# Pooling, dense MLP, state-space layer and top-two expert MLP trunk

A Trainium2 kernel in Tile, and a series of changes to it. Each change is traced through the code, then its result is given.

The kernel carries 256 tokens in `xs` through a pooling mixer, a dense MLP, a state-space layer and eight experts, and adds each result to `xs`. `Stream` loads weight chunks by DMA into tiles of tag `u`, splits each into a `hi` and a `lo` part on ScalarE and VectorE, and counts the 17 slots of `unit` and later the 5 of `unit2` itself. TensorE multiplies the parts into PSUM tiles of tags `a` and `b`; expert products sit in `tc.If` blocks that choose between a long and a short list. `gather` picks each expert's tokens from `hnh` and `hnl` with one-hot matmuls, and `scatter` adds the outputs back. A last block, `tc.If(more > 0)`, handles experts with more than 128 tokens; Tile derives all waits from the tiles' readers and writers.

## The inputs

The reference program's inputs, by name, type and shape:

~~~text
x: float32 [1, 256, 1024]
pool_norm_w: float32 [1, 1024]
pool_w: float32 [1, 4, 256, 256]
pool_scale: float32 [1, 1024]
dense_norm_w: float32 [1, 1024]
dense_w_gate: float32 [1, 1024, 2816]
dense_w_up: float32 [1, 1024, 2816]
dense_w_down: float32 [1, 2816, 1024]
ssd_norm_w: float32 [1, 1024]
ssd_w_in: float32 [1, 1024, 6176]
ssd_conv_w: float32 [1, 4, 4096]
ssd_conv_b: float32 [1, 4096]
ssd_dt_bias: float32 [1, 32]
ssd_a_log: float32 [1, 32]
ssd_d: float32 [1, 32]
ssd_gate_norm_w: float32 [1, 2048]
ssd_w_out: float32 [1, 2048, 1024]
moe_norm_w: float32 [1, 1024]
moe_w_router: float32 [1, 1024, 8]
moe_w_gate: float32 [1, 8, 1024, 3584]
moe_w_up: float32 [1, 8, 1024, 3584]
moe_w_down: float32 [1, 8, 3584, 1024]
final_norm_w: float32 [1024]
~~~

## The kernel

This version passes the check below. Parts that the changes do not touch are left out, as marked.

~~~python
from contextlib import ExitStack
import concourse.bass as bass
import concourse.tile as tile
from concourse import mybir
from concourse._compat import with_exitstack
F32 = mybir.dt.float32
F32R = mybir.dt.float32r
BF16 = mybir.dt.bfloat16
I32 = mybir.dt.int32
AF = mybir.ActivationFunctionType
ALU = mybir.AluOpType
AX = mybir.AxisListType
P = 128
D = 1024
T = 256
WINDOWS = (2, 4, 8, 16)
NFD = 11
NPAIR = 4
NE = 8
NFB = 7
NEG = -1e30
C_PN, C_GN, C_CB, C_CW, C_DTB, C_AL, C_MN, C_RT = 0, 8, 24, 56, 184, 185, 186, 194
C_ID = 258
C_IOTA, C_INV, C_TRI8 = C_ID + 128, C_ID + 256, C_ID + 260
NCOL = C_ID + 324
B_ID, B_NEG, B_TRI, B_ONE, B_SEL = 0, 128, 256, 384, 512
NBF = 544
NU = 17
NQ = 9
NQA = 15
NU2 = 5
NHT = 2
HALF = P // 2
NWARM = 12
NWARM2 = 3
class Stream:
    def __init__(self, nc, unit, chunks):
        self.nc, self.chunks = nc, chunks
        self.pools, self.of, self.cur, self.total, self.clock = [], {}, [], 0, 0
        self.add_pool(unit, NU)
        self.nd = self.ns = self.nu = 0
        self.raw, self.parts = {}, {}
        self.used = self.live = self.reserve = 0
        self.look, self.hold = 2, 1
    def add_pool(self, pool, n):
        self.pools.append((pool, [0] * n))
        self.total += n
    def get(self, shape, dt=F32):
        self.used += 1
        assert self.used <= self.total, "units"
        pool, times = min((p for p in self.pools if p[1]), key=lambda p: p[1][0])
        times.pop(0)
        t = pool.tile(shape, dt, tag="u", name="u")
        self.of[id(t)] = (t, times)
        return t
    def put(self, *tiles):
        for t in tiles:
            self.clock += 1
            self.of.pop(id(t))[1].append(self.clock)
            self.used -= 1
    def pump(self, to=1 << 30):
        while self.nd < min(len(self.chunks), to):
            if self.total - self.used <= max(0, self.look + self.hold - self.live) + 1 + self.reserve:
                break
            src, scale = self.chunks[self.nd]
            t = self.get([P, src.shape[-1]])
            self.nc.sync.dma_start(t, src)
            self.raw[self.nd] = t
            self.nd += 1
    def ahead(self, to):
        while self.ns < min(to, len(self.chunks)):
            i = self.ns
            src, scale = self.chunks[i]
            n = src.shape[-1]
            if i not in self.raw:
                self.pump(i + 1)
            raw = self.raw.pop(i)
            hi, lo = self.get([P, n], F32R), self.get([P, n], F32R)
            if i == 0:
                for h in range(2):
                    c = slice(h * D, (h + 1) * D)
                    self.nc.scalar.activation(hi[:, c], raw[:, c], AF.Copy)
                    if h == 0:
                        self.nc.vector.tensor_sub(lo[:, c], raw[:, c], hi.bitcast(F32)[:, c])
                self.rest = lambda: (self.nc.vector.tensor_sub(lo[:, D:], raw[:, D:], hi.bitcast(F32)[:, D:]),
                                     self.put(raw))
            elif scale is None:
                self.nc.scalar.activation(hi, raw, AF.Copy)
                self.nc.vector.tensor_sub(lo, raw, hi.bitcast(F32))
            else:
                for p, s in enumerate(range(0, n, D)):
                    c, w = slice(s, s + D), scale[p]
                    self.nc.scalar.activation(hi[:, c], raw[:, c], AF.Copy, scale=w)
                    self.nc.vector.scalar_tensor_tensor(lo[:, c], raw[:, c], w, hi.bitcast(F32)[:, c],
                                                        op0=ALU.mult, op1=ALU.subtract)
            if i:
                self.put(raw)
            self.live += 1
            self.parts[i] = (hi, lo)
            self.ns += 1
            self.pump()
    def next(self, k, look=None):
        self.ahead(self.nu + 1 + (self.look if look is None else look))
        hi, lo = self.parts.pop(self.nu)
        self.cur.append((hi, lo))
        self.nu += 1
        return (hi.rearrange("p (k f) -> p k f", k=k), lo.rearrange("p (k f) -> p k f", k=k))
    def done(self, n=1):
        for _ in range(n):
            self.put(*self.cur.pop(0))
        self.live -= n
        self.pump()
@with_exitstack
def trunk_kernel(ctx, tc, x, cols, bands, cbf, rows, dskip, poolw, dgate, dup, ddown, wdt, wxbc, wz, wout,
                 mgate, mup, mdown, out, stop=None):
    nc = tc.nc
    cst = ctx.enter_context(tc.tile_pool(name="cst", bufs=1))
    unit = ctx.enter_context(tc.tile_pool(name="unit", bufs=NU))
    qp = ctx.enter_context(tc.tile_pool(name="qp", bufs=NQ))
    sm = ctx.enter_context(tc.tile_pool(name="sm", bufs=1))
    psA = ctx.enter_context(tc.tile_pool(name="psA", bufs=4, space=bass.MemoryType.PSUM))
    psB = ctx.enter_context(tc.tile_pool(name="psB", bufs=4, space=bass.MemoryType.PSUM))
    ctx.enter_context(tc.manual_schedule())
    mm, act, dve, pool = nc.tensor.matmul, nc.scalar.activation, nc.vector, nc.gpsimd
    def pa(shape=(P, 512), dt=F32):
        return psA.tile(list(shape), dt, tag="a", name="a")
    one_tag = []
    def pb(shape=(P, 512), dt=F32):
        if one_tag:
            return pa(shape, dt)
        return psB.tile(list(shape), dt, tag="b", name="b")
    def q(shape=(P, 512), dt=F32):
        return qp.tile(list(shape), dt, tag="q", name="q")
    small_n = [0]
    def small(shape, dt=F32, bufs=1):
        small_n[0] += 1
        return sm.tile(list(shape), dt, name=f"s{small_n[0]}")
    xs = cst.tile([P, 2, D], F32, name="xs")
    col = cst.tile([P, NCOL], F32, name="col")
    cb = cst.tile([P, NBF], BF16, name="cb")
    rowp = ctx.enter_context(tc.tile_pool(name="rowp", bufs=1))
    def row(i, eng=None, pool=None):
        t = (pool or rowp).tile([P, D], F32, tag="row", name="row")
        (eng or nc.scalar).dma_start(t, bass.AP(tensor=rows.tensor, offset=rows.offset + i * D,
                                                ap=[[0, P], [1, D]]))
        return t
    core_scope = ctx.enter_context(ExitStack())
    padp = core_scope.enter_context(tc.tile_pool(name="padp", bufs=1))
    qap = core_scope.enter_context(tc.tile_pool(name="qap", bufs=NQA))
    def qa(shape=(P, 512), dt=F32):
        return qap.tile(list(shape), dt, tag="qa", name="qa")
    xv = x.rearrange("(t p) d -> p t d", p=P)
    for t in range(2):
        nc.sync.dma_start(xs[:, t], xv[:, t])
    dsk = cst.tile([P, 32], F32, name="dsk")
    chunks = [(poolw, None)]
# ... lines 157 to 169 left out
    def gu(src, b):
        return [(src[b // NFB, b % NFB, h], None) for h in range(2)]
# ... lines 172 to 183 left out
    eps6 = cst.tile([P, 1], F32, name="eps6")
    eps5 = cst.tile([P, 1], F32, name="eps5")
    dve.memset(eps6, 1e-6)
    dve.memset(eps5, 1e-5)
    def table(f):
        act(small([P, 1]), eps6, f)
    def mean_square(src, junk, parts, h, on_act=True):
        c = slice(h * 512, (h + 1) * 512)
        if on_act:
            act(junk[:, c], src[:, c], AF.Square, accum_out=parts[:, h:h + 1])
        else:
            dve.scalar_tensor_tensor(junk[:, c], src[:, c], 1.0, src[:, c], op0=ALU.mult, op1=ALU.mult,
                                     accum_out=parts[:, h:h + 1])
    def rstd(parts):
        s1, rs = small([P, 1]), small([P, 1])
        dve.tensor_add(s1, parts[:, 0:1], parts[:, 1:2])
        act(s1, s1, AF.Sqrt, scale=1.0 / D, bias=eps6)
        dve.reciprocal(rs, s1)
        return rs
    def hilo(hi, lo, src):
        act(hi, src, AF.Copy)
        dve.tensor_sub(lo, src, hi.bitcast(F32))
    def norm(t, w, junk, add):
        parts = small([P, 2])
        for h in range(2):
            add(t, h)
            mean_square(xs[:, t], junk, parts, h)
        rs = rstd(parts)
        for h in range(2):
            c = slice(h * 512, (h + 1) * 512)
            dve.scalar_tensor_tensor(junk[:, c], xs[:, t, c], rs, w[:, c], op0=ALU.mult, op1=ALU.mult)
    def norm_T(t, junk, th, tl):
        for kk in range(2):
            ps = pb((P, 4, P))
            for k in range(4):
                nc.tensor.transpose(ps[:, k], junk[:, (4 * kk + k) * P:(4 * kk + k + 1) * P], ident)
            d = (slice(None), slice(4 * kk, 4 * kk + 4), slice(t * P, (t + 1) * P))
            hilo(th[d], tl[d], ps)
    def wst(ps, wh, wl, f, xh, xl, ks):
        n = len(ks)
        c = slice(f * P, (f + 1) * P)
        for i, k in enumerate(ks):
            mm(ps, wh[:, k, c], xh[:, k], start=i == 0, stop=False)
            mm(ps, wh[:, k, c], xl[:, k], start=False, stop=False)
        for i, k in enumerate(ks):
            mm(ps, wl[:, k, c], xh[:, k], start=False, stop=i == n - 1)
    between = []
    def rows_mm(acc, tiles, start, stop, by_half=False):
        n = len(tiles)
        ops = []
# ... lines 234 to 243 left out
    def finish(src):
        for t in range(2):
            nc.sync.dma_start(out.rearrange("(t p) d -> p t d", p=P)[:, t], src[:, t])
# ... lines 247 to 263 left out
    pool.memset(warm, 0.0)
    wps = pa()
    for i in range(NWARM):
        mm(wps, warm[:, :P], warm[:, 512:], start=True, stop=True)
    parts2 = [small([P, 2]), small([P, 2])]
    sums, rs2 = [small([P, 1]) for t in range(2)], [small([P, 1]) for t in range(2)]
    def half(t, h):
        c = slice(h * 512, (h + 1) * 512)
        act(hh[:, t, c], xs[:, t, c], AF.Copy, scale=rs2[t])
        return lambda: dve.scalar_tensor_tensor(hl[:, t, c], xs[:, t, c], rs2[t], hh.bitcast(F32)[:, t, c],
                                                op0=ALU.mult, op1=ALU.subtract)
    def root(t):
        dve.tensor_add(sums[t], parts2[t][:, 0:1], parts2[t][:, 1:2])
        act(sums[t], sums[t], AF.Sqrt, scale=1.0 / D, bias=eps6)
    pool.tensor_copy(band[:, :, :144], bandb[:, :, :144])
    pool.tensor_copy(band[:, :, 256:384], bandb[:, :, 144:])
    for h in range(2):
        mean_square(xs[:, 0], xn[:, 0], parts2[0], h, h == 0)
    root(0)
    dve.reciprocal(rs2[0], sums[0])
    lows = [half(0, 0), half(0, 1)]
    mean_square(xs[:, 1], xn[:, 1], parts2[1], 0, False)
    lows[0]()
    mean_square(xs[:, 1], xn[:, 1], parts2[1], 1)
    root(1)
    lows[1]()
# ... lines 290 to 293 left out
    st.ahead(1)
    pps = [[pa((P, T)), pb((P, T))] for g in range(4)]
    for t in range(2):
        for g in range(4):
            for c in range(2):
                ch = slice((2 * g + c) * P, (2 * g + c + 1) * P)
                o = pps[g][c][:, t * P:]
                b = band[:, g, 256:384] if t else band[:, g, :256]
                mm(o, hh[:, t, ch], b, start=t == 0, stop=False)
                mm(o, hl[:, t, ch], b, start=False, stop=t == 1)
    pTs = []
    for g in range(4):
        ph, pl = q((P, 2, T), F32R), q((P, 2, T), F32R)
        for c in range(2):
            w = col[:, C_PN + 2 * g + c:C_PN + 2 * g + c + 1]
            act(ph[:, c], pps[g][c], AF.Copy, scale=w)
            dve.scalar_tensor_tensor(pl[:, c], pps[g][c], w, ph.bitcast(F32)[:, c], op0=ALU.mult, op1=ALU.subtract)
        pTs.append((ph, pl))
    st.rest()
    free(bandu, band, hh, hl)
    pwh, pwl = st.next(8, 0)
    th, tl = U([P, 8, T], F32R), U([P, 8, T], F32R)
    acc = [[pa(), pa()] for t in range(2)]
    for i in range(NWARM2):
        mm(acc[0][0], warm[:, :P], warm[:, 512:], start=True, stop=True)
    def pool_y(t):
        for g in range(4):
            o = acc[t][g // 2][:, (g % 2) * 256:(g % 2) * 256 + 256]
            ph, pl = pTs[g]
            for c in range(2):
                l = slice(t * P, (t + 1) * P)
                mm(o, ph[:, c, l], pwh[:, 2 * g + c], start=c == 0, stop=False)
                mm(o, ph[:, c, l], pwl[:, 2 * g + c], start=False, stop=False)
                mm(o, pl[:, c, l], pwh[:, 2 * g + c], start=False, stop=c == 1)
    def add_pool(t, h):
        s = slice(h * 512, (h + 1) * 512)
        y = qa()
        if t:
            dve.tensor_mul(y, acc[t][h], w_scale[:, s])
        else:
            for i in range(2):
                g = slice(i * 256, i * 256 + 256)
                dve.scalar_tensor_tensor(y[:, g], acc[t][h][:, g], col[:, C_INV + 2 * h + i:C_INV + 2 * h + i + 1],
                                         w_scale[:, h * 512 + i * 256:h * 512 + i * 256 + 256],
                                         op0=ALU.mult, op1=ALU.mult)
        dve.tensor_add(xs[:, t, s], xs[:, t, s], y)
    def add_acc(t, h):
        s = slice(h * 512, (h + 1) * 512)
        dve.tensor_add(xs[:, t, s], xs[:, t, s], acc[t][h])
    if stop == "pool":
        for t in range(2):
            pool_y(t)
            for h in range(2):
                add_pool(t, h)
        return finish(xs)
    pool_y(0)
    norm(0, w_dense, xn[:, 0], add_pool)
# ... lines 351 to 354 left out
    def first_block(t):
        l = slice(t * P, (t + 1) * P)
        ps = pb((P, 2, 256))
        for i, (wh, wl) in enumerate(first):
            for k in range(8):
                a, b = th[:, k, l], tl[:, k, l]
                mm(ps[:, i], a, wh[:, k], start=k == 0, stop=False)
                mm(ps[:, i], a, wl[:, k], start=False, stop=False)
                mm(ps[:, i], b, wh[:, k], start=False, stop=k == 7)
        return ps
    def first_act(ps):
        sil = q((P, 256))
        act(sil, ps[:, 0], AF.Silu)
        dve.tensor_mul(sil, sil, ps[:, 1])
        return sil
# ... lines 370 to 381 left out
    def down(f, parts, w=None, ts=(0, 1)):
        dh, dl = w or st.next(2)
        for t in ts:
            l = slice(t * P, (t + 1) * P)
            rows_mm(acc[t], [(parts[0][:, c, l], parts[1][:, c, l], dh[:, c], dl[:, c]) for c in range(2)],
                    f == 0, f == NFD - 1, f == NFD - 1)
        if w is None:
            st.done()
# ... lines 390 to 444 left out
    nega = cst.tile([P, 1], F32, name="nega")
    nc.scalar.dma_start(dsk, bass.AP(tensor=dskip.tensor, offset=dskip.offset, ap=[[0, P], [1, 32]]))
    acs3 = padp.tile([96, T], BF16, name="acs3")
    tmaj = padp.tile([P, 2, P], F32, name="tmaj")
# ... lines 449 to 508 left out
    def hb(what, c, j):
        o = what * 32 + 8 * j
        return tmaj[:, c, o:o + 8, None].to_broadcast([P, 8, 64])
    pads = [padp.tile([P, 2, T + 4], F32, name=f"pad{i}") for i in range(2)]
# ... lines 513 to 534 left out
    def z_tile(zps, t, i, wh, wl):
        l = slice(t * P, (t + 1) * P)
        for k in range(4):
            mm(zps[t], th[:, 4 * i + k, l], wh[:, k], start=i == 0 and k == 0, stop=False)
            mm(zps[t], tl[:, 4 * i + k, l], wh[:, k], start=False, stop=False)
        for k in range(4):
            mm(zps[t], th[:, 4 * i + k, l], wl[:, k], start=False, stop=i == 1 and k == 3)
    def z_chunk(zps, i):
        wh, wl = st.next(4)
        for t in range(2):
            z_tile(zps, t, i, wh, wl)
        st.done()
    yT = {}
    ssq = cst.tile([P, 2, NPAIR], F32, name="ssq")
    def core(j, B, C, X, sz):
# ... lines 550 to 555 left out
        def x_tokens(c):
            ps = pa((P, 2, 2, P))
            for i in range(2):
                for s in range(2):
                    nc.tensor.transpose(ps[:, i, s], X[i][:, s, c * P:(c + 1) * P], ident)
            xt.append(qa((P, 8, 64)))
            act(xt[c].rearrange("p h d -> p (h d)"), ps.rearrange("p i s d -> p (i s d)"), AF.Copy)
# ... lines 563 to 579 left out
        W = {}
# ... lines 581 to 599 left out
        S = qa((P, 2, 256))
        act(S, sps, AF.Copy)
        def diag(c):
            yps = pa((P, 8, 64))
            for h in range(8):
                mm(yps[:, h], W[h // 4, c][:, h % 4], xdt[c][:, h], start=True, stop=True)
            return yps
        def gated(c, eng):
            yf = xd[c].rearrange("p h d -> p (h d)")
            eng.tensor_mul(yf, yf, sz[c])
            return lambda: act(sz[c], yf, AF.Square, accum_out=ssq[:, c, j:j + 1])
# ... lines 611 to 637 left out
    def step(*js):
        for j in js:
            if j in cores:
                next(cores[j], None)
    for j in range(NPAIR):
# ... lines 643 to 660 left out
        B = xbc_chunk(16 + 2 * j)
# ... lines 662 to 664 left out
        C = xbc_chunk(24 + 2 * j)
# ... lines 666 to 676 left out
        X = []
# ... lines 678 to 688 left out
    def add_out(t, h):
        s = slice(h * 512, (h + 1) * 512)
        dve.scalar_tensor_tensor(xs[:, t, s], acc[t][h], rgr[:, t:t + 1], xs[:, t, s], op0=ALU.mult, op1=ALU.add)
    def route_x(t, h):
        s = slice(h * 512, (h + 1) * 512)
        xw = q()
        pool.tensor_mul(xw, xs[:, t, s], w_moe[:, s])
        act(hnh[:, t, s], xw, AF.Copy)
        return lambda eng: eng.tensor_sub(hnl[:, t, s], xw, hnh.bitcast(F32)[:, t, s])
    def route_T(t):
        xT = [q((P, 4, P)), q((P, 4, P))]
        for kk in range(2):
            ps = pa((P, 4, P))
            for k in range(4):
                nc.tensor.transpose(ps[:, k], xs[:, t, (4 * kk + k) * P:(4 * kk + k + 1) * P], ident)
            (act(xT[kk], ps, AF.Copy) if kk else dve.tensor_copy(xT[kk], ps))
        return xT
    def route_l(t, xT):
        lps = pa((P, 8))
        def part(k):
            return lambda: mm(lps, xT[k // 4][:, k % 4], rtw[:, k], start=k == 0, stop=k == 7)
        return lps, [part(k) for k in range(8)]
    def out_proj(o, w=None, ts=(0, 1), by_half=False):
        wh, wl = w or st.next(2)
        yh, yl = yT[o // 4]
        k = [(2 * o + e) % 8 for e in range(2)]
        for t in ts:
            l = slice(t * P, (t + 1) * P)
            rows_mm(acc[t], [(yh[:, k[e], l], yl[:, k[e], l], wh[:, e], wl[:, e]) for e in range(2)],
                    o == 0, o == 7, by_half)
        if w is None:
            st.done()
    tri8 = col[:, C_TRI8:C_TRI8 + 64].rearrange("p (a e) -> p a e", a=8)
# ... lines 722 to 724 left out
    def choose(t):
        other = lg[:, t, None, :].to_broadcast([P, 8, 8])
        own = lg[:, t, :, None].to_broadcast([P, 8, 8])
        dve.tensor_tensor(cgt[:, t], other, own, op=ALU.is_gt)
        dve.tensor_tensor(ceq[:, t], other, own, op=ALU.is_equal)
        dve.tensor_mul(ceq[:, t], ceq[:, t], tri8)
        dve.tensor_add(cgt[:, t], cgt[:, t], ceq[:, t])
        dve.tensor_reduce(rank[:, t], cgt[:, t], axis=AX.X, op=ALU.add)
        dve.tensor_scalar(selb[:, t], rank[:, t], 1.5, None, op0=ALU.is_lt)
    st.reserve, st.look = 2, 2
    acc = [[pb(), pb()] for t in range(2)]
    for o in range(6):
        out_proj(o)
        step(*([NPAIR - 2, NPAIR - 1] if o < 2 else [NPAIR - 1]))
        if o == 3:
            free(*yT[0])
    step(NPAIR - 1)
    core_scope.close()
    unit2 = ctx.enter_context(tc.tile_pool(name="unit2", bufs=NU2))
    htp = ctx.enter_context(tc.tile_pool(name="htp", bufs=NHT))
    st.add_pool(unit2, NU2)
    def U2(shape, dt=F32):
        return unit2.tile(shape, dt, tag="u", name="u")
    table(AF.Sqrt)
    rg, rgr = small([P, 2]), small([P, 2])
    dve.tensor_reduce(rg, ssq, axis=AX.X, op=ALU.add)
    act(rg, rg, AF.Sqrt, scale=1.0 / 2048, bias=eps5)
    dve.reciprocal(rgr, rg)
    last = [st.next(2, 2), st.next(2, 1)]
    hnh, hnl = U([P, 2, D], F32R), U([P, 2, D], F32R)
    for i in range(2):
        out_proj(6 + i, last[i], (0,))
    sq2 = [small([P, 2]) for t in range(2)]
    junk = [q(), q()]
    for h in range(2):
        add_out(0, h)
        act(junk[0], xs[:, 0, h * 512:(h + 1) * 512], AF.Square, accum_out=sq2[0][:, h:h + 1])
    rs2 = [rstd(sq2[0])]
    out_proj(6, last[0], (1,))
# ... lines 764 to 770 left out
    for h in range(2):
        add_out(1, h)
        act(junk[1], xs[:, 1, h * 512:(h + 1) * 512], AF.Square, accum_out=sq2[1][:, h:h + 1])
    free(*yT[1])
    st.hold = 2
    st.done(2)
    if stop == "ssd":
        return finish(xs)
    xT = route_T(1)
    lps1, parts = route_l(1, xT)
    for p in parts:
        p()
    for low in [route_x(1, h) for h in range(2)]:
        low(pool)
    wps = pb()
    def keep_warm(n):
        for i in range(n):
            mm(wps, cb[:, B_ID:B_ID + P], cb[:, :512], start=True, stop=True)
# ... lines 789 to 793 left out
    table(AF.Exp)
    pps = pb((P, 2, 8))
    tri, ones = cb[:, B_TRI:B_TRI + P], cb[:, B_ONE:B_ONE + P]
    mm(pps[:, 0], tri, selb[:, 0], start=True, stop=True)
    mm(pps[:, 1], ones, selb[:, 0], start=True, stop=False)
    mm(pps[:, 1], tri, selb[:, 1], start=False, stop=True)
    cps = pb((P, 8))
    mm(cps, ones, selb[:, 0], start=True, stop=False)
    mm(cps, ones, selb[:, 1], start=False, stop=True)
    pos1 = cst.tile([P, 2, 8], F32, name="pos1")
    dve.tensor_mul(pos1, pps, sel)
    nh, pos_o, pos_e = small([P, 8]), cst.tile([P, 2, 8], F32, name="pos_o"), cst.tile([P, 2, 8], F32, name="pos_e")
# ... lines 806 to 809 left out
    few = cst.tile([P, 8], F32, name="few")
    dve.tensor_scalar(few, cps, HALF + 0.5, None, op0=ALU.is_lt)
    many = cst.tile([P, 8], I32, name="many")
    dve.tensor_scalar(many, cps, HALF + 0.5, None, op0=ALU.is_gt)
    shift = cst.tile([P, P], F32R, name="shift")
    pool.memset(shift.bitcast(F32)[:, HALF:], 0.0)
    pool.tensor_copy(shift[:, :HALF], ident[:, HALF:])
    comb = cst.tile([P, 2, 8, 2], F32, name="comb")
    flag = cst.tile([P, 1], I32, name="flag")
# ... lines 819 to 836 left out
    def gather(e0, pos, alloc=U):
        pr = Pair()
        pr.D = q((P, 2, 2, P), F32R)
        Dp = pr.D.rearrange("p t e (s a) -> p t e s a", a=2)
        for a in range(2):
            dve.tensor_tensor(Dp[:, :, :, :, a], iota1[:, None, None, :HALF].to_broadcast([P, 2, 2, HALF]),
                              pos[a][:, :, e0:e0 + 2, None].to_broadcast([P, 2, 2, HALF]), op=ALU.is_equal)
        pr.x = [alloc([P, 8, 2, P], F32R) for e in range(2)]
        Dv = pr.D.rearrange("p t e s -> p t (e s)")
        if e0 == 0 and pos[2] is pos1:
            keep_warm(3)
        yield pr
        for kk in range(4):
            ph, pl = pa((P, 2, T)), pb((P, 2, T))
            for src, ps in ((hnh, ph), (hnl, pl)):
                for k in range(2):
                    c = slice((2 * kk + k) * P, (2 * kk + k + 1) * P)
                    for t in range(2):
                        mm(ps[:, k], src[:, t, c], Dv[:, t], start=t == 0, stop=t == 1)
            for e in range(2):
                s = slice(e * P, (e + 1) * P)
                act(pr.x[e][:, 2 * kk:2 * kk + 2, 0], ph[:, :, s], AF.Copy)
            for e in range(2):
                s = slice(e * P, (e + 1) * P)
                dve.tensor_copy(pr.x[e][:, 2 * kk:2 * kk + 2, 1], pl[:, :, s])
            if kk == 0:
                plain = q((P, 2, 2, P))
                dve.tensor_tensor(plain, iota1[:, None, None, :].to_broadcast([P, 2, 2, P]),
                                  pos[2][:, :, e0:e0 + 2, None].to_broadcast([P, 2, 2, P]), op=ALU.is_equal)
            yield pr
        ps = pb((P, 2, 2))
        for e in range(2):
            for i, one_hot in enumerate((pr.D.bitcast(F32), plain)):
                for t in range(2):
                    mm(ps[:, e, i:i + 1], one_hot[:, t, e], comb[:, t, e0 + e, i:i + 1], start=t == 0, stop=t == 1)
        pr.g = small([P, 2, 2])
        dve.tensor_copy(pr.g, ps)
        yield pr
    def transposed_slots(pr, e, dt=None):
        ps = pb((P, 2, P))
        for t in range(2):
            nc.tensor.transpose(ps[:, t], pr.D.bitcast(F32)[:, t, e], ident)
        dt = dt or sm.tile([P, 2, P], F32R, tag="dt", name="dt", bufs=2)
        act(dt, ps, AF.Copy)
        return dt
    def scatter_part(dt, yh, yl, t, h):
        ps = pa() if h else pb()
        mm(ps, dt[:, t], yh[h], start=True, stop=False)
        mm(ps, dt[:, t], yl[h], start=False, stop=True)
        s = slice(h * 512, (h + 1) * 512)
        dve.tensor_add(xs[:, t, s], xs[:, t, s], ps)
    def scatter(dt, yh, yl):
        for t in range(2):
            for h in range(2):
                scatter_part(dt, yh, yl, t, h)
    def gate_out(acc, g, y=None):
        y = y or [q(dt=F32R) for _ in range(4)]
        yh, yl = y[:2], y[2:]
        for h in range(2):
            act(yh[h], acc[h], AF.Copy, scale=g)
            dve.scalar_tensor_tensor(yl[h], acc[h], g, yh[h].bitcast(F32), op0=ALU.mult, op1=ALU.subtract)
        return yh, yl
    todo = []
    def either(e, large, small):
        ready = todo[:]
        todo.clear()
        def products(ops):
            for o in ops:
                mm(*o[:3], start=o[3], stop=o[4], skip_group_check=True)
        def fold(m, low, ps):
            mm(ps, m, low, start=False, stop=True, skip_group_check=True)
        with tc.If(many_r[e] > 0) as branch:
            n = len(large) - 4
            products(large[:n])
            for f, m, low, ps, _ in ready:
                if f != e:
                    fold(m, low, ps)
            products(large[n:])
        with branch.Else():
            n = len(small) - 4
            products(small[:n])
            for f, m, low, ps, _ in ready:
                fold(m, low, ps)
            products(small[n:])
        for t in ready:
            t[-1]()
    shifts = {}
    def later(e, ps, then):
        low = q(dt=F32R)
        act(low, ps, AF.Copy)
        todo.append((e, shifts.get(e, shift), low, ps, then))
    def gmm(ps, b):
        e = b // NFB
        x = pair[e // 2].x[e % 2]
        large, small = [], []
        halves = [st.next(4) for i in range(1 if b == 1 else 2)]
        for i in range(2):
            if i == len(halves):
                either(e, large, small)
                large, small = [], []
                halves.append(st.next(4))
            wh, wl = halves[i]
            ends = [], []
            for k in range(4):
                kk, first, last = 4 * i + k, i == 0 and k == 0, i == 1 and k == 3
                both = x[:, kk].rearrange("p a s -> p (a s)")[:, ::2]
                large += [(ps, x[:, kk, 0], wh[:, k], first, False), (ps, x[:, kk, 1], wh[:, k], False, False)]
                ends[0].append((ps, x[:, kk, 0], wl[:, k], False, last))
                small.append((ps, both, wh[:, k], first, False))
                ends[1].append((ps, both, wl[:, k], False, last))
            large += ends[0]
            small += ends[1]
        either(e, large, small)
        st.done(2)
    pair = {}
    pr = None
    gen = gather(0, (pos_e, pos_o, pos1))
    pair[0] = next(gen)
    combine()
    for _ in range(4):
        next(gen)
    many_r = []
    def load_flag():
        e = len(many_r)
        many_r.append(nc.values_load(many[0:1, e:e + 1], engines=(mybir.EngineType.PE,), min_val=0, max_val=1,
                                     skip_runtime_bounds_check_because="a comparison's result"))
    load_flag()
    st.ahead(st.nu + 2)
    def gate(b):
        ps, sil, e = pa(), q(), b // NFB
        gmm(ps, b)
        def then():
            act(sil, ps, AF.Silu, scale=pair[e // 2].g[:, e % 2, 1:2])
            if b == nbs - 1:
                table(AF.Sqrt)
        later(e, ps, then)
        return sil
    def up(b, sil):
        ps, e = pa(), b // NFB
        gmm(ps, b)
        later(e, ps, lambda: dve.scalar_tensor_tensor(sil, ps, pair[e // 2].g[:, e % 2, 1:2], sil,
                                                      op0=ALU.mult, op1=ALU.mult))
        return sil
    def Tr(h):
        ps = pb((P, 4, P))
        for k in range(4):
            nc.tensor.transpose(ps[:, k], h[:, k * P:(k + 1) * P], ident)
        hx = htp.tile([P, 4, P, 2], F32R, tag="ht", name="ht")
        hilo(hx[:, :, :, 0], hx[:, :, :, 1], ps)
        return hx
    def down_part(b, acc, hx, tiles):
        first, last = b % NFB == 0, b % NFB == NFB - 1
        large, small = [], []
        for ks, (dh, dl) in zip(tiles, [st.next(len(ks)) for ks in tiles]):
            ends = [], []
            for i, k in enumerate(ks):
                both = hx[:, k].rearrange("p s a -> p (s a)")[:, :P]
                for h in range(2):
                    c = slice(h * 512, (h + 1) * 512)
                    s, z = first and k == 0, last and k == 3
                    large.append((acc[h], hx[:, k, :, 0], dh[:, i, c], s, False))
                    small.append((acc[h], both, dh[:, i, c], s, False))
                    ends[0].append((acc[h], hx[:, k, :, 0], dl[:, i, c], False, z))
                    ends[1].append((acc[h], both, dl[:, i, c], False, z))
                for h in range(2):
                    large.append((acc[h], hx[:, k, :, 1], dh[:, i, slice(h * 512, (h + 1) * 512)], False, False))
            large += ends[0]
            small += ends[1]
        if len(tiles) == 1 and len(tiles[0]) == 1:
            large.sort(key=lambda o: o[0] is acc[1])
            small.sort(key=lambda o: o[0] is acc[1])
        either(b // NFB, large, small)
        st.done(len(tiles))
    both = ((0, 1), (2, 3))
    st.reserve = 0
    sil = gate(0)
    next(gen)
    h = up(0, sil)
    pend = gen = acc = None
    for b in range(nbs - 3):
        e, fb = b // NFB, b % NFB
        if e % 2 == 0 and fb == NFB - 4 and e + 2 < NE:
            st.reserve = 2
        if fb == NFB - 2 and e + 1 < NE:
            shifts[e + 1] = q((P, P), F32R)
            act(shifts[e + 1], shift, AF.Copy, scale=few[:, e + 1:e + 2])
        if fb == 2 and e + 1 < NE:
            load_flag()
        if b == 4:
            more = nc.values_load(flag[0:1, 0:1], min_val=0, max_val=1,
                                  skip_runtime_bounds_check_because="a comparison's result")
        sil = gate(b + 1)
        hx = Tr(h)
        if pend is not None:
            scatter(*pend)
            pend = None
        if e % 2 == 1 and fb == 0 and e + 1 < NE:
            gen = gather(e + 1, (pos_e, pos_o, pos1))
            st.reserve = 0
        if gen is not None:
            pair[e // 2 + 1] = next(gen)
            if fb == NFB - 2:
                gen = None
        h = up(b + 1, sil)
        if (b + 1) % NFB == NFB - 1:
            free(pair[e // 2].x[e % 2])
        if fb == 0:
            acc = [pb(), pb()]
            shifts.clear()
        pr = pair[e // 2]
        if fb == NFB - 1:
            dt = transposed_slots(pr, e % 2)
        down_part(b, acc, hx, both)
        if fb == NFB - 1:
            pend = (dt,) + gate_out(acc, pr.g[:, e % 2, 0:1])
    hT = []
    sil = gate(nbs - 2)
    hT.append(Tr(h))
    h = up(nbs - 2, sil)
    sil = gate(nbs - 1)
    h2 = up(nbs - 1, sil)
    hT.append(Tr(h))
    free(pr.x[1])
    dt = transposed_slots(pr, 1)
    down_part(nbs - 3, acc, hT[0], both)
    down_part(nbs - 2, acc, hT[1], both[:1])
    hT.append(Tr(h2))
    down_part(nbs - 2, acc, hT[1], both[1:])
    down_part(nbs - 1, acc, hT[2], both[:1])
    for k in both[1]:
        down_part(nbs - 1, acc, hT[2], ((k,),))
    assert st.nu == len(chunks)
    one_tag.append(1)
    with tc.If(more > 0):
        pos2 = [small([P, 2, 8]) for a in range(3)]
        dve.tensor_scalar(pos2[2], pos1, -128.0, None, op0=ALU.add)
        dve.tensor_scalar(pos2[1], pos2[2], 0.5, None, op0=ALU.mult)
        dve.tensor_scalar(pos2[0], pos2[1], 0.5, None, op0=ALU.add)
        for e in range(NE):
            if e % 2 == 0:
                for pr2 in gather(e, pos2, U2):
                    pass
            acc2 = [pa(), pa()]
            for fb in range(NFB):
                pss = []
                for src in (mgate, mup):
                    ps = pa()
                    for i in range(2):
                        w = U2([P, 4, 512])
                        nc.sync.dma_start(w.rearrange("p k f -> p (k f)"), src[e, fb, i])
                        for k in range(4):
                            kk = 4 * i + k
                            mm(ps, pr2.x[e % 2].bitcast(F32)[:, kk, 0], w[:, k], start=kk == 0, stop=False)
                            mm(ps, pr2.x[e % 2].bitcast(F32)[:, kk, 1], w[:, k], start=False, stop=kk == 7)
                    pss.append(ps)
                h, g = q(), pr2.g[:, e % 2, 1:2]
                act(h, pss[0], AF.Silu, scale=g)
                dve.scalar_tensor_tensor(h, pss[1], g, h, op0=ALU.mult, op1=ALU.mult)
                ps = pb((P, 4, P))
                for k in range(4):
                    nc.tensor.transpose(ps[:, k], h[:, k * P:(k + 1) * P], ident)
                hT2 = q((P, 4, P))
                act(hT2, ps, AF.Copy)
                for i in range(2):
                    w = U2([P, 2, D])
                    nc.sync.dma_start(w.rearrange("p k f -> p (k f)"), mdown[e, fb, i])
                    for k in range(2):
                        kk = 2 * i + k
                        for hf in range(2):
                            mm(acc2[hf], hT2[:, kk], w[:, k, hf * 512:(hf + 1) * 512],
                               start=fb == 0 and kk == 0, stop=fb == NFB - 1 and kk == 3)
            dt2 = transposed_slots(pr2, e % 2, q((P, 2, P), F32R))
            scatter(dt2, *gate_out(acc2, pr2.g[:, e % 2, 0:1]))
    one_tag.clear()
    table(AF.Sqrt)
    y = [U([P, 2, 512], F32R) for h in range(2)]
    yh, yl = gate_out(acc, pr.g[:, 1, 0:1], [y[h][:, i] for i in range(2) for h in range(2)])
    ov = out.rearrange("(t p) d -> p t d", p=P)
    o = U([P, 2, D])
    jk = U([P, 2, D])
    sq = [small([P, 2]) for t in range(2)]
    def final(t, h):
        scatter_part(dt, yh, yl, t, h)
        mean_square(xs[:, t], jk[:, t], sq[t], h)
        if t:
            s = slice(h * 512, (h + 1) * 512)
            pool.tensor_mul(o[:, 1, s], xs[:, 1, s], w_fin[:, s])
    sums, rs = [small([P, 1]) for t in range(2)], [small([P, 1]) for t in range(2)]
    def root(t):
        dve.tensor_add(sums[t], sq[t][:, 0:1], sq[t][:, 1:2])
        act(sums[t], sums[t], AF.Sqrt, scale=1.0 / D, bias=eps6)
# ... lines 1128 to 1133 left out
    for h in range(2):
        s = slice(h * 512, (h + 1) * 512)
        dve.scalar_tensor_tensor(o[:, 0, s], xs[:, 0, s], rs[0], w_fin[:, s], op0=ALU.mult, op1=ALU.mult)
        nc.sync.dma_start(ov[:, 0, s], o[:, 0, s])
        if h == 0:
# ... lines 1139 to 1144 left out
def _columns(v, n):
    return v.reshape(n, P).T
def layout(np, inputs):
# ... lines 1148 to 1153 left out
    tt = np.arange(P)[:, None]
    for g, w in enumerate(WINDOWS):
        to = np.arange(T)[None, :]
        cnt = np.minimum(to + 1, w)
# ... lines 1158 to 1166 left out
    tri8 = np.broadcast_to((np.arange(8)[None, :] < np.arange(8)[:, None]).astype(f32).reshape(1, 64), (P, 64))
    four = lambda v: np.concatenate([v.reshape(32, 1)] * 4, axis=0)
    r["cols"] = np.concatenate([
        _columns(a["pool_norm_w"], 8), _columns(a["ssd_gate_norm_w"], 16), _columns(a["ssd_conv_b"], 32),
# ... lines 1171 to 1188 left out
    def kf(w, n):
        return w.reshape(8, P, n, 256).transpose(2, 1, 0, 3).reshape(n, P, 2048)
    def kd(w, n):
        return w.reshape(n, 2, P, D).transpose(0, 2, 1, 3).reshape(n, P, 2048)
# ... lines 1193 to 1205 left out
_INS = ["x", "cols", "bands", "cbf", "rows", "dskip", "poolw", "dgate", "dup", "ddown", "wdt", "wxbc", "wz", "wout",
        "mgate", "mup", "mdown"]
def kernel(**inputs):
# ... lines 1209 to 1214 left out
    for name in _INS:
        v = np.ascontiguousarray(arrays[name])
        feed[f"in_{name}"] = v
        args.append(nc.dram_tensor(f"in_{name}", v.shape, mybir.dt.from_np(v.dtype), kind="ExternalInput").ap())
    args.append(nc.dram_tensor("out_0", (T, D), F32, kind="ExternalOutput").ap())
# ... lines 1220 to 1224 left out
~~~

## The check

Each version is built for the chip and then run in the instruction-level simulator with its race detector on. The run must end, and the outputs must be finite and agree with the reference within bounds. A version can fail by a data race (a PSUM bank conflict among them), a semaphore race, a deadlock, NaN or inf, wrong values, a read of memory that it has not written, or a refusal by the build. The simulator fills memory that was never written with NaN and refuses most reads of bytes that still belong to an earlier tile. Tile gives a tile its slot at its first write; tiles of one tag take their slots in the order in which the code first writes them, while other ready work may be reordered; a deadlock over slots is found when the kernel is built.

## Change 1, to the kernel above

~~~diff
--- before.py
+++ after.py
@@ -885,10 +885,15 @@
         mm(ps, dt[:, t], yl[h], start=False, stop=True)
         s = slice(h * 512, (h + 1) * 512)
         dve.tensor_add(xs[:, t, s], xs[:, t, s], ps)
-    def scatter(dt, yh, yl):
+    def scatter(*ys):
         for t in range(2):
             for h in range(2):
-                scatter_part(dt, yh, yl, t, h)
+                ps = pa() if h else pb()
+                ops = [(dt[:, t], y[h]) for dt, yh, yl in ys for y in (yh, yl)]
+                for i, (d, y) in enumerate(ops):
+                    mm(ps, d, y, start=i == 0, stop=i == len(ops) - 1)
+                s = slice(h * 512, (h + 1) * 512)
+                dve.tensor_add(xs[:, t, s], xs[:, t, s], ps)
     def gate_out(acc, g, y=None):
         y = y or [q(dt=F32R) for _ in range(4)]
         yh, yl = y[:2], y[2:]
@@ -1012,11 +1017,11 @@
     sil = gate(0)
     next(gen)
     h = up(0, sil)
-    pend = gen = acc = None
+    pend, gen, acc, held = [], None, None, None
     for b in range(nbs - 3):
         e, fb = b // NFB, b % NFB
         if e % 2 == 0 and fb == NFB - 4 and e + 2 < NE:
-            st.reserve = 2
+            st.reserve = 3
         if fb == NFB - 2 and e + 1 < NE:
             shifts[e + 1] = q((P, P), F32R)
             act(shifts[e + 1], shift, AF.Copy, scale=few[:, e + 1:e + 2])
@@ -1027,9 +1032,12 @@
                                   skip_runtime_bounds_check_because="a comparison's result")
         sil = gate(b + 1)
         hx = Tr(h)
-        if pend is not None:
+        if len(pend) == 2 or pend and e + 2 >= NE:
             scatter(*pend)
-            pend = None
+            pend = []
+            if held is not None:
+                free(held)
+                held = None
         if e % 2 == 1 and fb == 0 and e + 1 < NE:
             gen = gather(e + 1, (pos_e, pos_o, pos1))
             st.reserve = 0
@@ -1045,10 +1053,14 @@
             shifts.clear()
         pr = pair[e // 2]
         if fb == NFB - 1:
-            dt = transposed_slots(pr, e % 2)
+            dt = transposed_slots(pr, e % 2, q((P, 2, P), F32R) if e % 2 == 0 and e + 2 < NE else None)
         down_part(b, acc, hx, both)
         if fb == NFB - 1:
-            pend = (dt,) + gate_out(acc, pr.g[:, e % 2, 0:1])
+            y = None
+            if e % 2 == 0 and e + 2 < NE:
+                held = U([P, 4, 512], F32R)
+                y = [held[:, i] for i in range(4)]
+            pend.append((dt,) + gate_out(acc, pr.g[:, e % 2, 0:1], y))
     hT = []
     sil = gate(nbs - 2)
     hT.append(Tr(h))
@@ -1106,7 +1118,7 @@
                             mm(acc2[hf], hT2[:, kk], w[:, k, hf * 512:(hf + 1) * 512],
                                start=fb == 0 and kk == 0, stop=fb == NFB - 1 and kk == 3)
             dt2 = transposed_slots(pr2, e % 2, q((P, 2, P), F32R))
-            scatter(dt2, *gate_out(acc2, pr2.g[:, e % 2, 0:1]))
+            scatter((dt2,) + gate_out(acc2, pr2.g[:, e % 2, 0:1]))
     one_tag.clear()
     table(AF.Sqrt)
     y = [U([P, 2, 512], F32R) for h in range(2)]
~~~

For all pairs but the last, the change keeps an even expert's gated output in `held` and its slots in a `q` tile, and adds both experts of a pair to `xs` through one PSUM accumulation per piece. Two things are to be checked: whether `held` and the two `x` tiles of the next `gather` always find free units, and whether the `q` slots suffice while the even expert's `dt` waits.

With `st.reserve = 3` from `fb` = 3 of an even `e`, and `live` = 2 after `st.done(2)`, `pump` stops at 2 + 1 + 3 = 6 free units. `held` leaves 5. The next `gate` splits two chunks, each taking two units and returning `raw`: 3, 4, 2, 3. Its `st.done(2)` returns four and `pump` takes one: 6. The two `x` tiles leave 4 and `st.reserve` becomes 0; `up` goes 2, 3, 2, 0, 1. The count never passes 22, and `free(held)` stands after `scatter`'s matmuls, before the next `held`.

For `q` the tightest point is the `gate` after an odd expert. Live then are the next pair's `D`, the waiting `dt`, one `shifts` tile, `h`, four tiles of `gate_out` and `low`: 1 + 1 + 1 + 1 + 4 + 1 = 9 of `NQ` = 9. `sil` is first written in `then`, during `up`; before that `Tr(h)` and `scatter(*pend)` have read `h`, `dt` and the four. After experts 0, 2 and 4 the four lie in `held`, and after expert 6 no `dt` lies in `q`, so fewer slots are used.

Verdict: it passes the check.

Result: the version passed the check.

## Change 2, to the kernel above

~~~diff
--- before.py
+++ after.py
@@ -744,7 +744,7 @@
     htp = ctx.enter_context(tc.tile_pool(name="htp", bufs=NHT))
     st.add_pool(unit2, NU2)
     def U2(shape, dt=F32):
-        return unit2.tile(shape, dt, tag="u", name="u")
+        return unit.tile(shape, dt, tag="u", name="u")
     table(AF.Sqrt)
     rg, rgr = small([P, 2]), small([P, 2])
     dve.tensor_reduce(rg, ssq, axis=AX.X, op=ALU.add)
@@ -1063,9 +1063,6 @@
     hT.append(Tr(h2))
     down_part(nbs - 2, acc, hT[1], both[1:])
     down_part(nbs - 1, acc, hT[2], both[:1])
-    for k in both[1]:
-        down_part(nbs - 1, acc, hT[2], ((k,),))
-    assert st.nu == len(chunks)
     one_tag.append(1)
     with tc.If(more > 0):
         pos2 = [small([P, 2, 8]) for a in range(3)]
@@ -1108,6 +1105,9 @@
             dt2 = transposed_slots(pr2, e % 2, q((P, 2, P), F32R))
             scatter(dt2, *gate_out(acc2, pr2.g[:, e % 2, 0:1]))
     one_tag.clear()
+    for k in both[1]:
+        down_part(nbs - 1, acc, hT[2], ((k,),))
+    assert st.nu == len(chunks)
     table(AF.Sqrt)
     y = [U([P, 2, 512], F32R) for h in range(2)]
     yh, yl = gate_out(acc, pr.g[:, 1, 0:1], [y[h][:, i] for i in range(2) for h in range(2)])
~~~

The change takes the `U2` tiles from `unit` instead of `unit2` and moves the last two `down_part` calls and the assertion behind the `tc.If(more > 0)` block. Two things are to be checked: whether `unit` has slots for the `U2` tiles beside those `st` still holds, and whether `acc`, `hT[2]` and the pending weight parts stay intact across that block.

The body of `tc.If(more > 0)` takes two `x` tiles per pair of experts and six `w` tiles per `fb`: 4 × 2 + 8 × 7 × 6 = 344 tiles of tag `u`. `U2` draws them from `unit`, which has 17 slots. An `If` is scheduled as one unit with nothing from outside in between, so the slots its body newly takes must be free when it starts. `hnh` and `hnl` lie in `unit` and are read by `gather` in that body, which leaves 15 at most.

`acc` lies in tag `b`, and `one_tag` sends every `pb()` of the body to tag `a`; `hT[2]` lies in `htp`, which the body does not write. Their contents stay intact. With `st.look` 2, the call on `both[:1]` has already split the last two chunks, so four weight tiles are held too, whose last readers are the moved `down_part` calls.

The block thus waits for parts that end behind it. It can never start: a deadlock.

Verdict: it deadlocks.

Result: the version deadlocked.

~~~text
DeadlockException: Deadlock detected!
Tile u_14970 (needed by I-14960, BassTileConditionalBlock from kernel.py::1067) is waiting for a slot of tag 'u' (without tag= or offset=, a tile's tag is its name) of pool 'unit' (bufs=17); only 5 of that tag's slots are held (by u_14910, u_14935, u_14936, u_4251, u_4252), but this control-flow block can't start until as many are free as its body uses.
If the tiles on a line above must be live at the same time, raise bufs= for their tag or give some of them another tag.
  line 1220, in kernel: with tile.TileContext(nc) as tc:
~~~

## Change 3, on top of change 1

~~~diff
--- before.py
+++ after.py
@@ -1033,7 +1033,7 @@
         sil = gate(b + 1)
         hx = Tr(h)
         if len(pend) == 2 or pend and e + 2 >= NE:
-            scatter(*pend)
+            scatter(*[(d,) + y for d, y in zip(dts, pend)])
             pend = []
             if held is not None:
                 free(held)
@@ -1045,6 +1045,8 @@
             pair[e // 2 + 1] = next(gen)
             if fb == NFB - 2:
                 gen = None
+                if e + 3 == NE:
+                    free(hnh, hnl)
         h = up(b + 1, sil)
         if (b + 1) % NFB == NFB - 1:
             free(pair[e // 2].x[e % 2])
@@ -1053,14 +1055,14 @@
             shifts.clear()
         pr = pair[e // 2]
         if fb == NFB - 1:
-            dt = transposed_slots(pr, e % 2, q((P, 2, P), F32R) if e % 2 == 0 and e + 2 < NE else None)
+            dts = [transposed_slots(pr, i) for i in ([0] if e + 2 == NE else [0, 1] if e % 2 else [])]
         down_part(b, acc, hx, both)
         if fb == NFB - 1:
             y = None
             if e % 2 == 0 and e + 2 < NE:
                 held = U([P, 4, 512], F32R)
                 y = [held[:, i] for i in range(4)]
-            pend.append((dt,) + gate_out(acc, pr.g[:, e % 2, 0:1], y))
+            pend.append(gate_out(acc, pr.g[:, e % 2, 0:1], y))
     hT = []
     sil = gate(nbs - 2)
     hT.append(Tr(h))
~~~

The change transposes the slots of both experts of a pair together into `dts`, pairs them with `pend` at the scatter, and frees `hnh` and `hnl` after the last in-loop `gather`. Two things are to be checked: whether each `dts` entry matches its `pend` entry within the two `dt` slots, and whether nothing written after the `free` reads `hnh` or `hnl`.

At odd `e`, `dts` holds the slots of experts 0 and 1 of the pair, and `pend` received the even `gate_out` one expert earlier and the odd one just after, so `zip` matches. At `e` = 6 each has one entry. The scatter at the next `fb` = 0 reads the `dt` tiles before new ones are written, so two slots suffice.

`free(hnh, hnl)` runs at `e` = 5, `fb` = 5. Behind the loop, `gather(e, pos2, U2)` in `tc.If(more > 0)` still multiplies `src[:, t, c]` from both tiles. Tile keeps their two slots of `unit`, while `Stream` counts them free.

After `st.done(2)`, `pump` leaves 3 of 22 units; the next block's first split leaves 2 and its second takes both, 17 counted in `unit` against 15 really there. Between an expert's first and last blocks, running ahead returns only the current block's four tiles, spread over two pools. With at most one in `unit`, `lo` in `ahead` finds no slot. Raw chunks are split by it or after it, its own block needs it, and the `If` that ends `hnh` and `hnl` stands behind that block. Nothing can move.

Verdict: it deadlocks.

Result: the version deadlocked.

~~~text
DeadlockException: Deadlock detected!
Tile u_12925 (needed by I-12927, InstTensorTensor from kernel.py::89) is waiting for a slot of tag 'u' (without tag= or offset=, a tile's tag is its name) of pool 'unit' (bufs=17); all of that tag's slots are held by u_11246, u_12584, u_12674, u_12676, u_12733, u_12735, u_12788, u_12790, u_12854, u_12856, u_12911, u_12913, u_12920, u_12921, u_12924, u_4251, u_4252.
If the tiles on a line above must be live at the same time, raise bufs= for their tag or give some of them another tag.
  line 1234, in kernel: with tile.TileContext(nc) as tc:
~~~

## Change 4, to the kernel above

~~~diff
--- before.py
+++ after.py
@@ -93,8 +93,7 @@
                     self.nc.scalar.activation(hi[:, c], raw[:, c], AF.Copy, scale=w)
                     self.nc.vector.scalar_tensor_tensor(lo[:, c], raw[:, c], w, hi.bitcast(F32)[:, c],
                                                         op0=ALU.mult, op1=ALU.subtract)
-            if i:
-                self.put(raw)
+            self.put(raw)
             self.live += 1
             self.parts[i] = (hi, lo)
             self.ns += 1
@@ -309,7 +308,6 @@
             act(ph[:, c], pps[g][c], AF.Copy, scale=w)
             dve.scalar_tensor_tensor(pl[:, c], pps[g][c], w, ph.bitcast(F32)[:, c], op0=ALU.mult, op1=ALU.subtract)
         pTs.append((ph, pl))
-    st.rest()
     free(bandu, band, hh, hl)
     pwh, pwl = st.next(8, 0)
     th, tl = U([P, 8, T], F32R), U([P, 8, T], F32R)
@@ -743,6 +741,7 @@
     unit2 = ctx.enter_context(tc.tile_pool(name="unit2", bufs=NU2))
     htp = ctx.enter_context(tc.tile_pool(name="htp", bufs=NHT))
     st.add_pool(unit2, NU2)
+    st.hold = 2
     def U2(shape, dt=F32):
         return unit2.tile(shape, dt, tag="u", name="u")
     table(AF.Sqrt)
~~~

The change returns the first chunk's `raw` inside `ahead`, drops the `st.rest()` call, and also sets `st.hold` to 2 right after `unit2` is added. Two things are to be checked: whether `lo[:, D:]` of the first chunk is written before `pool_y` reads `pwl`, and whether `pump` with the larger `hold` still loads every chunk that `ahead` pops from `raw`.

`self.chunks[0]` is `(poolw, None)`, and `st.ahead(1)` takes the `i == 0` branch. That branch writes `hi` in both halves, but its `tensor_sub` into `lo` stands under `if h == 0` and covers columns 0 to 1023. Columns `D:` of `lo` are written only inside the lambda `self.rest`, whose single call `st.rest()` is deleted. The new `self.put(raw)` returns a unit and writes nothing.

`st.next(8, 0)` hands `lo` out as `pwl`, eight pieces of 256 columns; pieces 4 to 7 are `D:`. `pool_y(0)` reads `pwl[:, 2 * g + c]`. For `g` 0 and 1 these are pieces 0 to 3, all written. At `g` = 2, `c` = 0 the second `mm` takes `pwl[:, 4]`, which no instruction has written, and the simulator refuses the read.

The larger `hold` acts only after `st.add_pool(unit2, NU2)`: `pump` keeps at most one more unit free while five are added, so `ahead` still finds its chunks. The read in the pooling stage comes long before it in the run.

Verdict: it reads memory that it has not written, or goes out of bounds.

Result: the version read memory that it had not written, or went out of bounds.

~~~text
RuntimeError: Attempt to read data for sbuf tensor u_163 (id: 34) accessed memory that's uninitialized
~~~

## Change 5, to the kernel above

~~~diff
--- before.py
+++ after.py
@@ -987,24 +987,21 @@
     def down_part(b, acc, hx, tiles):
         first, last = b % NFB == 0, b % NFB == NFB - 1
         large, small = [], []
-        for ks, (dh, dl) in zip(tiles, [st.next(len(ks)) for ks in tiles]):
+        for ks in tiles:
+            dh, dl = st.next(len(ks))
             ends = [], []
             for i, k in enumerate(ks):
-                both = hx[:, k].rearrange("p s a -> p (s a)")[:, :P]
                 for h in range(2):
                     c = slice(h * 512, (h + 1) * 512)
                     s, z = first and k == 0, last and k == 3
                     large.append((acc[h], hx[:, k, :, 0], dh[:, i, c], s, False))
-                    small.append((acc[h], both, dh[:, i, c], s, False))
+                    small.append((acc[h], hx[:, k].rearrange("p s a -> p (s a)")[:, :P], dh[:, i, c], s, False))
                     ends[0].append((acc[h], hx[:, k, :, 0], dl[:, i, c], False, z))
-                    ends[1].append((acc[h], both, dl[:, i, c], False, z))
+                    ends[1].append((acc[h], hx[:, k].rearrange("p s a -> p (s a)")[:, :P], dl[:, i, c], False, z))
                 for h in range(2):
                     large.append((acc[h], hx[:, k, :, 1], dh[:, i, slice(h * 512, (h + 1) * 512)], False, False))
             large += ends[0]
             small += ends[1]
-        if len(tiles) == 1 and len(tiles[0]) == 1:
-            large.sort(key=lambda o: o[0] is acc[1])
-            small.sort(key=lambda o: o[0] is acc[1])
         either(b // NFB, large, small)
         st.done(len(tiles))
     both = ((0, 1), (2, 3))
~~~

The change calls `st.next` inside the loop of `down_part`, writes the `both` view in place, and drops the sort of `large` and `small` by accumulator. Two things are to be checked: whether every weight pair stays held until `either` has issued its products, and whether the unsorted order keeps each accumulator's `start` product first and its `stop` product last.

`st.next` pops a pair from `self.parts` and appends it to `self.cur`; only `st.done(len(tiles))` returns its units, and it stands after `either(b // NFB, large, small)`. Between the `st.next` calls of the new loop only Python lists grow, so `ahead` and `pump` emit the same instructions in the same order, and every pair is held while `either` issues its products. The view of `hx[:, k]` written in place is the same access pattern.

The sort acted only with a single `k`: the last two calls, `k` = 2 and 3 at `fb` = 6. There `first` is false, so no product has `start`; `z` is true only for `k == 3` and only in `ends`, which is appended last, once for each `h`. Six products in `large` and four in `small` now alternate between `acc[0]` and `acc[1]`. Each is 512 fp32 values, one 2 KiB bank; the Trainium skill ("PSUM — Partial Sum Buffer") ties accumulation to the written bank and columns, so neither disturbs the other. The sort was stable, so each accumulator keeps its own order.

Verdict: it passes the check.

Result: the version passed the check.

## Change 6, to the kernel above

~~~diff
--- before.py
+++ after.py
@@ -1063,9 +1063,6 @@
     hT.append(Tr(h2))
     down_part(nbs - 2, acc, hT[1], both[1:])
     down_part(nbs - 1, acc, hT[2], both[:1])
-    for k in both[1]:
-        down_part(nbs - 1, acc, hT[2], ((k,),))
-    assert st.nu == len(chunks)
     one_tag.append(1)
     with tc.If(more > 0):
         pos2 = [small([P, 2, 8]) for a in range(3)]
~~~

The change deletes the two closing `down_part` calls on `hT[2]` for `both[1]`, together with the assertion that all chunks were consumed. Two things are to be checked: whether `acc` holds every product of the last expert's down projection when `gate_out` reads it, and whether the units `st` still holds leave room for `y`, `o` and `jk`.

The last block's down projection runs over `k` = 0 to 3 of `hT[2]`. The call on `both[:1]` issues `k` = 0 and 1; the deleted calls issued 2 and 3, high and low parts, into both halves of `acc`. An expert sums 7 × 4 = 28 such pieces, and the last expert's `acc` now receives 26. No product of that sum has `stop`, which needs `k == 3`, but the Trainium skill ("PSUM — Partial Sum Buffer") gives that flag no observable effect on hardware, and the products into `acc` are issued with `skip_group_check=True`. `gate_out(acc, pr.g[:, 1, 0:1], ...)` therefore reads a readable but incomplete sum.

With `st.look` 2 the remaining call has split the two last chunks, so `st` counts four units that it never gives back. No raw chunk is left; with `hnh`, `hnl` and the four tiles of `y`, `o` and `jk` this makes ten of 22. Tile releases the unread parts after their last accessor, the split, so the `If` block gets its slots.

The run ends, but `scatter_part` adds to each token of the last expert an output that lacks 256 of its 3584 hidden columns, far more than rounding.

Verdict: it gives wrong values.

Result: the version gave wrong values.

~~~text
output 0 (1, 256, 1024): relative error 2.606e-02 (under 2e-2 is asked for); farthest at (0, 192, 650): -1.0488241910934448 for -0.7023739218711853
~~~
